# A change to a kernel

A Trainium2 kernel in raw Bass. Each change is traced through the code before it is run; then its result is given, and at the end why.

## The inputs

From the reference program:

~~~python
D_MODEL = 1024
BATCH = 1
SEQ = 512
DEPTH = 1
CHUNK = 64
Q_BLOCK = 128
N_HEADS = 8
HEAD_DIM = 64
ATTN_WIDTH = N_HEADS * 2 * HEAD_DIM
POOL_WINDOWS = (2, 4, 8, 16)
POOL_GROUP = 128
N_POOL_GROUPS = len(POOL_WINDOWS)
POOL_WIDTH = N_POOL_GROUPS * POOL_GROUP
IN_WIDTH = 3 * ATTN_WIDTH + POOL_WIDTH
N_BRANCHES = 2
N_BUCKETS = 32
MAX_DISTANCE = 128
MEM_LEN = 256
X_HEADS = 4
X_HEAD_DIM = D_MODEL // X_HEADS
N_EXPERTS = 32
TOP_K = 4
D_FF = D_MODEL
SWIGLU_ALPHA = 1.702
SWIGLU_LIMIT = 7.0
MOE_BLOCK = 128
EPS = 1e-6
kernel_name = "hybrid_diffattn_pool_moe_chunk_causal"
_drawn_inputs = setup_inputs
def setup_inputs(seed: int = 0) -> dict:
    key = jax.random.key(seed)
    ks = iter(jax.random.split(key, 40))
    L = DEPTH
    f32 = jnp.float32
    def nrm(shape, scale):
        return jax.random.normal(next(ks), shape, f32) * scale
    def gain(shape):
        return 1.0 + nrm(shape, 0.05)
    return {
        "x": nrm((BATCH, SEQ, D_MODEL), 1.0),
        "mem": nrm((BATCH, MEM_LEN, D_MODEL), 1.0),
        "norm_mix_g": gain((L, D_MODEL)),
        "w_in": nrm((L, D_MODEL, IN_WIDTH), D_MODEL ** -0.5),
        "lambda_q1": nrm((L, HEAD_DIM), 0.1),
        "lambda_k1": nrm((L, HEAD_DIM), 0.1),
        "lambda_q2": nrm((L, HEAD_DIM), 0.1),
        "lambda_k2": nrm((L, HEAD_DIM), 0.1),
        "rel_bias": nrm((N_BUCKETS, N_HEADS), 0.5),
        "subln_g": gain((L, 2 * HEAD_DIM)),
        "w_attn_up": nrm((L, ATTN_WIDTH, D_MODEL), ATTN_WIDTH ** -0.5),
        "pool_mix": nrm((L, N_POOL_GROUPS, POOL_GROUP, POOL_GROUP), POOL_GROUP ** -0.5),
        "pool_scale": 1.0 + nrm((L, POOL_WIDTH), 0.1),
        "w_pool_up": nrm((L, POOL_WIDTH, D_MODEL), POOL_WIDTH ** -0.5),
        "w_gate": nrm((L, D_MODEL, N_BRANCHES * D_MODEL), D_MODEL ** -0.5),
        "b_gate": nrm((L, N_BRANCHES * D_MODEL), 0.1),
        "w_out": nrm((L, D_MODEL, D_MODEL), D_MODEL ** -0.5),
        "norm_x_g": gain((L, D_MODEL)),
        "norm_mem_g": gain((L, D_MODEL)),
        "w_xq": nrm((L, D_MODEL, D_MODEL), D_MODEL ** -0.5),
        "w_xkv": nrm((L, D_MODEL, 2 * D_MODEL), D_MODEL ** -0.5),
        "w_xo": nrm((L, D_MODEL, D_MODEL), D_MODEL ** -0.5),
        "norm_ffn_g": gain((L, D_MODEL)),
        "w_router": nrm((L, D_MODEL, N_EXPERTS), D_MODEL ** -0.5),
        "b_router": nrm((L, N_EXPERTS), 0.01),
        "w_gu": nrm((L, N_EXPERTS, D_MODEL, 2 * D_FF), D_MODEL ** -0.5),
        "b_gu": nrm((L, N_EXPERTS, 2 * D_FF), 0.01),
        "w_down": nrm((L, N_EXPERTS, D_FF, D_MODEL), D_FF ** -0.5),
        "b_down": nrm((L, N_EXPERTS, D_MODEL), 0.01),
        "final_norm_g": gain((D_MODEL,)),
    }
def setup_inputs(seed=0):
    import zlib
    import numpy as np
    out = dict(_drawn_inputs(seed))
    spreads = {}
    factors = {'norm_x_g': 4.396, 'b_gu': 8.0, 'b_down': 8.0}
    for name, (base, spread) in spreads.items():
        noise = np.random.default_rng([zlib.crc32(name.encode()), seed]).standard_normal(out[name].shape)
        drawn = base * np.exp(spread * noise) if base else spread * noise
        out[name] = __import__('jax').numpy.asarray(drawn.astype(out[name].dtype))
    for name, factor in factors.items():
        out[name] = (out[name] * factor).astype(out[name].dtype)
    return out
~~~

## The kernel

This version passes the check below. Parts that the changes do not touch are left out, as marked.

~~~python
import math
from contextlib import ExitStack
import concourse.bass as bass
from concourse import mybir
from concourse.alu_op_type import AluOpType as ALU
F32 = mybir.dt.float32
F32R = mybir.dt.float32r
BF16 = mybir.dt.bfloat16
I32 = mybir.dt.int32
U32 = mybir.dt.uint32
ACT = mybir.ActivationFunctionType
AX = mybir.AxisListType
P = 128
D = 1024
KT = D // P
T = 512
TT = T // P
HEADS = 8
HD = 64
WINDOWS = (2, 4, 8, 16)
PAD = 16
CHUNK = 64
MEM = 256
XH = 4
E = 32
TOPK = 4
CAP = 96
EXTRA = T * TOPK // CAP
BLOCKS = E + EXTRA + 1
EPS = 1e-6
LAM_INIT = 0.8 - 0.6 * math.exp(0.0)
RELW = 640
NEG = -1e30
LIMIT = 7.0
ALPHA = 1.702
RING = 4
RAWS = 6
QTS = (0, 3, 1, 2)
UW = 2048
KB = 1024
SB0 = 16512
GROUPS = [("u", 1, 2, "dve"), ("q", 2, 2, "act"), ("k", 2, 2, "act"), ("v", 2, 2, "act"),
# ... lines 43 to 48 left out
    def __init__(self, name, c, index, first_unit, units, emptier, order):
        self.name, self.c, self.index = name, c, index
        self.first_unit, self.units = first_unit, units
        self.end_unit = first_unit + units
        self.emptier = emptier
        self.emptied = order + 1
        self.bank = 4 * (index % 2)
def plan_chunks():
    chunks, unit, emptied = [], 0, {"act": 0, "dve": 0}
    for name, n, units, emptier in GROUPS:
        for _ in range(n):
            c = sum(ch.name == name for ch in chunks)
            chunks.append(Chunk(name, c, len(chunks), unit, units, emptier, emptied[emptier]))
            unit += units
            emptied[emptier] += 1
    return chunks, unit
CHUNKS, DENSE_UNITS = plan_chunks()
assert DENSE_UNITS % RING == 0
OF = {name: [c for c in CHUNKS if c.name == name] for name, *_ in GROUPS}
VEC_ROWS = (("norm_mix_g", 8), ("norm_x_g", 8), ("norm_mem_g", 8), ("norm_ffn_g", 8), ("b_gate", 16),
            ("pool_scale", 4), ("subln_g", 1))
def bucket(rel):
    n = abs(rel)
    large = min(8 + sum(n * n >= 64 * 2 ** j for j in range(1, 9)), 15)
    return (16 if rel > 0 else 0) + (n if n < 8 else large)
def bucket_runs():
    runs = []
    for c in range(RELW):
        b = bucket(c - (T - 1))
        if runs and runs[-1][0] == b:
            runs[-1][2] = c + 1
        else:
            runs.append([b, c, c + 1])
    return runs
BUCKET_RUNS = bucket_runs()
def vec_column(name):
    at = 0
    for n, rows in VEC_ROWS:
        if n == name:
            return at
        at += rows
    raise KeyError(name)
def build(nc, A, out):
    with ExitStack() as ctx:
        def at(name, kb, shape, dt=F32):
            return nc.alloc_sbuf_tensor_at(name, shape, dt, offset=SB0 + int(kb * KB))
        small_at = [204 * KB]
        def small(name, shape, dt=F32):
            size = 4 if dt != BF16 else 2
            for n in shape[1:]:
                size *= n
            here = small_at[0]
            small_at[0] += (size + 31) // 32 * 32
            assert SB0 + small_at[0] <= 229344, name
            return nc.alloc_sbuf_tensor_at(name, shape, dt, offset=SB0 + here)
        def sem(name):
            return ctx.enter_context(nc.semaphore(name))
# ... lines 106 to 129 left out
        X = at("X", 160, [P, TT, D])
# ... lines 131 to 152 left out
        bias3 = at("bias3", 176, [96, 3 * D], BF16)
        btmp = at("btmp", 184, [96, 3 * D], BF16)
        junk_ffn = at("junk_ffn", 192, [P, D])
        gain_ffn = at("gain_ffn", 128, [P, D])
        gain_out = at("gain_out", 132, [P, D])
        xg = at("xg", 96, [CAP, D])
        xhi = at("xhi", 100, [P, KT, CAP], F32R)
        xlo = at("xlo", 104, [P, KT, CAP], F32R)
        glu = at("glu", 108, [CAP, D])
        sig = at("sig", 112, [CAP, D])
        lin = at("lin", 116, [CAP, D])
        hid = at("hid", 120, [CAP, D])
        ahi = at("ahi", 124, [P, KT, CAP], F32R)
        alo = at("alo", 136, [P, KT, CAP], F32R)
        ybuf = at("ybuf", 140, [CAP, D])
        added = at("added", 0, [P, TT, D])
        mark = at("mark", 183.0625, [1, 2])
# ... lines 170 to 185 left out
        def later(name, shape, dt=F32):
            size = 4 if dt != BF16 else 2
            for n in shape[1:]:
                size *= n
            here = late[0]
            late[0] += (size + 31) // 32 * 32
            return nc.alloc_sbuf_tensor_at(name, shape, dt, offset=SB0 + here)
        sel_gu = at("sel_gu", 182, [3 * E, CAP], BF16)
        sel_dn = at("sel_dn", 182.25, [3 * E, CAP], BF16)
        pick = at("pick", 182.5, [96, E], BF16)
        idx_cur = at("idx_cur", 182.75, [CAP, 1], I32)
        ycur = at("ycur", 183, [CAP, 2], I32)
# ... lines 198 to 200 left out
        ctl = at("ctl", 183.5, [1, EXTRA + 1], I32)
        entry = at("entry", 183.875, [P, TT * TOPK, 2], I32)
        tokf = at("tokf", 183.6875, [P, TT])
        first_idx = at("first_idx", 183.75, [CAP, 2], I32)
        logit = later("logit", [P, TT, E])
        top8 = later("top8", [P, TT, 8])
        topi = later("topi", [P, TT, 8], U32)
# ... lines 208 to 227 left out
        over_base = at("over_base", 148.5, [P, E])
        iota_j = at("iota_j", 148.75, [P, EXTRA])
        iota_s = at("iota_s", 150, [P, CAP])
        first_sel = at("first_sel", 140, [P, 2, TT, CAP])
        brt = at("brt", 149, [P, E])
        esum = at("esum", 149.25, [P, 2, TT])
        biasrep = at("biasrep", 152, [P, HEADS, RELW])
# ... lines 235 to 240 left out
        ps = ctx.enter_context(nc.psum_tensor("ps", [P, 8, 512], F32))
        hf_rows = nc.dram_tensor("hf_rows", [T + CAP, D], F32, kind="Internal").ap()
        slot_table = nc.dram_tensor("slot_table", [CAP * BLOCKS, 2], I32, kind="Internal").ap()
        moe_rows = nc.dram_tensor("moe_rows", [T + CAP, D], F32, kind="Internal").ap()
        bias_rows = nc.dram_tensor("bias_rows", [HEADS, P, RELW], F32, kind="Internal").ap()
        raw_landed = [sem(f"raw_landed{i}") for i in range(RAWS)]
        hi_done, lo_done, unit_used = sem("hi_done"), sem("lo_done"), sem("unit_used")
# ... lines 248 to 277 left out
        rlT_ps, rlT_ready = sem("rlT_ps"), sem("rlT_ready")
        first_sel_ready, first_ps, first_ready = sem("first_sel_ready"), sem("first_ps"), sem("first_ready")
        zeros_ready = sem("zeros_ready")
        idx_copied, gathered, x_turned, x_hi, x_ready = (
            sem(n) for n in ("idx_copied", "gathered", "x_turned", "x_hi", "x_ready"))
        sel_gu_ready, sel_dn_ready, gu_biased, dn_biased = (
            sem(n) for n in ("sel_gu_ready", "sel_dn_ready", "gu_biased", "dn_biased"))
        glu_ready, gu_read, sig_ready, t_ready, hid_ready, a_turned, a_hi, a_ready = (
            sem(n) for n in ("glu_ready", "gu_read", "sig_ready", "t_ready", "hid_ready", "a_turned",
# ... lines 287 to 292 left out
        NORM_X, NORM_MEM, NORM_HX, NORM_FFN, NORM_OUT = range(5)
        SQ_BEFORE = {NORM_X: 0, NORM_MEM: TT, NORM_HX: TT + 2, NORM_FFN: 2 * TT + 2}
        W = {"q": (A["w_in"][0], 0), "k": (A["w_in"][0], D), "v": (A["w_in"][0], 2 * D), "u": (A["w_in"][0], 3 * D),
# ... lines 296 to 298 left out
        UNITS = [(ch, h) for ch in CHUNKS for h in range(ch.units)]
        MAIN, TAIL = DENSE_UNITS - 4, DENSE_UNITS
        STEPS = HEADS * TT
        def landed(u):
            return 16 * (u // RING + 1)
        def moe_landed(m):
            dense_loads = DENSE_UNITS // RING if m % RAWS < RING else 0
            return 16 * (dense_loads + m // RAWS + 1)
# ... lines 307 to 311 left out
            def dense_unit(u):
                ch, half = UNITS[u]
                w, col = W[ch.name]
                if u >= RING:
                    sp.wait_ge(lo_done, u - RING + 1)
                src = w[half * 512:half * 512 + 512, col + ch.c * 512:col + ch.c * 512 + 512]
                dst = raw[:, u % RING, :].rearrange("p (k n) -> p k n", k=4)
                sp.dma_start(dst, src.rearrange("(k p) n -> p k n", p=P)).then_inc(raw_landed[u % RING], 16)
            for u in range(DENSE_UNITS):
                dense_unit(u)
            def gate_up_unit(e, k, m, lo_value=None):
                src = A["w_gu"][0][bass.ds(e, 1), k * P:(k + 1) * P, :].rearrange("a p n -> p (a n)")
                if lo_value is not None:
                    sp.wait_ge(lo_done, lo_value)
                sp.dma_start(raws[m % RAWS], src).then_inc(raw_landed[m % RAWS], 16)
            def down_unit(e, j, m, lo_value):
                src = A["w_down"][0][bass.ds(e, 1), 2 * j * P:(2 * j + 2) * P, :].rearrange(
                    "a (k p) n -> p (a k) n", p=P)
                sp.wait_ge(lo_done, lo_value)
                sp.dma_start(raws[m % RAWS].rearrange("p (k n) -> p k n", k=2), src
                             ).then_inc(raw_landed[m % RAWS], 16)
# ... lines 333 to 363 left out
        def _(pool):
# ... lines 365 to 424 left out
            g.iota(tokf[:, :], [[P, TT]], base=0, channel_multiplier=1,
                   allow_small_or_imprecise_dtypes=True).then_inc(late_const, 1)
            g.iota(iota_s[:, :], [[1, CAP]], base=0, channel_multiplier=0,
                   allow_small_or_imprecise_dtypes=True).then_inc(late_const, 1)
            g.memset(pick[:, :], 1.0).then_inc(const_step, 1)
            for n in range(3):
                pool.wait_ge(const_step, 4 + n)
# ... lines 432 to 435 left out
            pool.dma_start(slot_table.rearrange("(s b) a -> s (b a)", b=BLOCKS), empty[:, :, :].rearrange("s b a -> s (b a)")
                           ).then_inc(table_zeroed, 16)
            def gather(block_column, copied, turned_before):
                pool.wait_ge(table_in, 16)
                pool.wait_ge(x_turned, turned_before)
                g.tensor_copy(idx_cur[:, :], slots[:, bass.ds(block_column, 1), 0]).then_inc(idx_copied, 1)
                pool.wait_ge(rows_zeroed, 16 * (TT + 2))
                pool.wait_ge(hf_stored, 16 * TT)
                pool.wait_ge(idx_copied, copied)
                g.indirect_dma_start(out=xg[:, :], out_offset=None, in_=hf_rows,
                                     in_offset=bass.IndirectOffsetOnAxis(ap=idx_cur[:, :], axis=0)
                                     ).then_inc(gathered, 16)
            def select(sel, e, ready, biased=None, used=None):
                pool.wait_ge(const_step, 7)
                if used is not None:
                    pool.wait_ge(biased, used)
                g.tensor_copy(sel[:, :], pick[:, bass.ds(e, 1)].broadcast_to([3 * E, CAP])).then_inc(ready, 1)
            def add_rows(block_column, ready, before=None):
                if before is not None:
                    pool.wait_ge(y_added, before)
                g.tensor_copy(ycur[:, :], slots[:, bass.ds(block_column, 1), :].rearrange("s b a -> s (b a)")
                              ).then_inc(ycur_ready, 1)
                pool.wait_ge(rows_zeroed, 16 * (TT + 2))
                pool.wait_ge(y_copied, ready)
                pool.wait_ge(ycur_ready, ready)
                g.tensor_tensor(mark[:, 0:1], ident[0:1, 0:1], ident[0:1, 1:2], ALU.add)
                g.indirect_dma_start(out=moe_rows, out_offset=bass.IndirectOffsetOnAxis(ap=ycur[:, 0:1], axis=0),
                                     in_=ybuf[:, :], in_offset=None, compute_op=ALU.add).then_inc(y_added, 16)
            def gather_first(e):
                pool.wait_ge(first_ready, e + 1)
                g.indirect_dma_start(out=xg[:, :], out_offset=None, in_=hf_rows,
                                     in_offset=bass.IndirectOffsetOnAxis(ap=first_idx[:, e:e + 1], axis=0)
                                     ).then_inc(gathered, 16)
            select(sel_gu, 0, sel_gu_ready)
            select(sel_dn, 0, sel_dn_ready)
            pool.wait_ge(hf_stored, 16 * TT)
            gather_first(0)
            pool.wait_ge(x_turned, 1)
            gather_first(1)
            select(sel_gu, 1, sel_gu_ready, gu_biased, 1)
            pool.wait_ge(table_zeroed, 16)
            pool.wait_ge(dest_ready, 1)
            pool.wait_ge(gate_ready, 1)
            for n in range(TT * TOPK):
                g.indirect_dma_start(
                    out=slot_table, out_offset=bass.IndirectOffsetOnAxis(ap=dest[:, n:n + 1], axis=0),
                    in_=entry[:, n, :], in_offset=None).then_inc(table_filled, 16)
            pool.wait_ge(table_filled, 16 * TT * TOPK)
            pool.dma_start(slots[:, :, :].rearrange("s b a -> s (b a)"), slot_table.rearrange("(s b) a -> s (b a)", b=BLOCKS)
                           ).then_inc(table_in, 16)
            gather(2, 1, 2)
            select(sel_dn, 1, sel_dn_ready, dn_biased, 1)
            select(sel_gu, 2, sel_gu_ready, gu_biased, 2)
            gather(3, 2, 3)
# ... lines 490 to 511 left out
        def _(act):
            s = nc.scalar
            prepared = [0]
            def prep(u):
                act.wait_ge(raw_landed[u % RING], landed(u))
                if u >= RING:
                    act.wait_ge(unit_used, u - RING + 1)
                s.activation(whi[:, u % RING, :], raw[:, u % RING, :], ACT.Copy).then_inc(hi_done, 1)
            def prep_to(end):
                while prepared[0] < min(end, DENSE_UNITS + RING):
                    prep(prepared[0])
                    prepared[0] += 1
            def squares(which, tiles, src, junk):
                for t in tiles:
                    if t > 0:
                        act.wait_ge(sq_done, SQ_BEFORE[which] + t)
                    s.activation(junk, src(t), ACT.Square, accum_out=stat[:, which, t:t + 1]).then_inc(sq_done, 1)
            def turn_evac(turn, base, hi, gcol):
                for k in range(KT):
                    act.wait_ge(turned, KT * turn + k + 1)
                    s.activation(hi[:, k, :], ps[:, (base + k) % 8, :], ACT.Copy, scale=vecT[:, gcol + k:gcol + k + 1]
                                 ).then_inc(turn_hi, 1)
            def read_chunk(ch, tile, last=4, extra=None, held_back=0):
                act.wait_ge(unit_used, ch.end_unit)
                if extra:
                    act.wait_ge(*extra)
                for i in range(last):
                    ins = tile(i, ps[:, ch.bank + i, :])
                ins.then_inc(act_emptied, 1)
                prep_to(ch.end_unit + RING - held_back)
# ... lines 542 to 610 left out
            def gate1_evac(ch):
                read_chunk(ch, lambda i, b: s.activation(
                    gate1[:, 4 * ch.c + i, :], b, ACT.Sigmoid,
                    bias=vecT[:, bg + 8 + 4 * ch.c + i:bg + 8 + 4 * ch.c + i + 1]))
# ... lines 615 to 642 left out
            def cross_out(h):
                for j in range(2):
                    act.wait_ge(xo_ps, 2 * h + j + 1)
                    s.activation(oThi[:, 2 * h + j, :], ps[:, 4 + j, :], ACT.Copy).then_inc(xo_hi, 1)
# ... lines 647 to 669 left out
            for t in range(TT):
                act.wait_ge(hf_ready, t + 1)
                act.dma_start(hf_rows[t * P:(t + 1) * P, :], hf_tile[t]).then_inc(hf_stored, 16)
            for k in range(KT):
                act.wait_ge(hfT_ps, k + 1)
                s.activation(hfT[:, k, :], ps[:, (OF["xo"][0].bank + k) % 8, :], ACT.Copy).then_inc(hfT_ready, 1)
            act.wait_ge(rlT_ps, 1)
            s.activation(logitT[:, :], ps[0:E, OF["xo"][0].bank, :], ACT.Copy).then_inc(rlT_ready, 1)
            prep_to(DENSE_UNITS + RING)
            act.wait_ge(top_sub, 1)
            s.activation(gatew[:, :], gatew[:, :], ACT.Exp).then_inc(top_exp, 1)
            def hi(m, raw_value, used_value):
                act.wait_ge(raw_landed[m % RAWS], raw_value)
                act.wait_ge(unit_used, used_value)
                s.activation(whi[:, m % RING, :], raws[m % RAWS], ACT.Copy).then_inc(hi_done, 1)
            def gate(i1):
                act.wait_ge(glu_ready, i1)
                s.activation(sig[:, :], glu[:, :], ACT.Sigmoid, scale=ALPHA).then_inc(sig_ready, 1)
            def x_part(i1):
                act.wait_ge(x_turned, i1)
                s.activation(xhi[:, :, :], ps[:, 6:8, :].rearrange("p b (k n) -> p (b k) n", n=P)[:, :, 0:CAP], ACT.Copy
                             ).then_inc(x_hi, 1)
            def a_part(i1):
                act.wait_ge(a_turned, i1)
                s.activation(ahi[:, :, :], ps[:, 6:8, :].rearrange("p b (k n) -> p (b k) n", n=P)[:, :, 0:CAP], ACT.Copy
                             ).then_inc(a_hi, 1)
            def weigh(i1, used_value):
                act.wait_ge(ycur_ready, i1)
                act.wait_ge(unit_used, used_value)
                s.activation(ybuf[:, :], ps[0:CAP, 4:6, :].rearrange("p b n -> p (b n)"), ACT.Copy, scale=ycur[:, 1:2].bitcast(F32)
                             ).then_inc(y_copied, 1)
            U = DENSE_UNITS
            x_part(1)
            for j in range(4, 12):
                if j == 11:
                    gate(1)
                    x_part(2)
                hi(j, moe_landed(j), U + j - RING + 1)
            def block(i, last=False):
                for j in range(4, 12):
                    if j == 7:
                        a_part(i + 0)
                    hi(j + 8, 32 * i + (moe_landed(j + 8) - 32), 12 * i + (MAIN + j - RING + 1))
                gate(i + 1)
                x_part(i + 2)
                for j in range(12, 16):
                    if last and j == 13:
                        a_part(i + 1)
                    hi(j + 8, 32 * i + (moe_landed(j + 8) - 32), 12 * i + (MAIN + j - RING + 1))
                weigh(i + 0, 12 * i + (MAIN + 12))
# ... lines 720 to 742 left out
        def _(dve):
# ... lines 744 to 746 left out
            def link(ins):
                links[0] += 1
                ins.then_inc(chain, 1)
                dve.wait_ge(chain, links[0])
            def prep_to(end):
                while prepared[0] < min(end, DENSE_UNITS + RING):
                    u = prepared[0]
                    dve.wait_ge(hi_done, u + 1)
                    v_.tensor_tensor(wlo[:, u % RING, :], raw[:, u % RING, :], whi[:, u % RING, :].bitcast(F32),
                                     ALU.subtract).then_inc(lo_done, 1)
                    prepared[0] += 1
            def rstd(sums, width):
                n = sums.shape[-1]
                y, t = newton[:, 0, 0:n], newton[:, 1, 0:n]
                link(v_.tensor_scalar(sums, sums, 1.0 / width, EPS, ALU.mult, ALU.add))
                link(v_.tensor_scalar(y.bitcast(I32), sums.bitcast(I32), -0.5, float(0x5F3759DF), ALU.mult, ALU.add))
                for step in range(3):
                    link(v_.scalar_tensor_tensor(out=t, in0=y, scalar=-0.5, in1=y, op0=ALU.mult, op1=ALU.mult))
                    link(v_.tensor_tensor(t, t, sums, ALU.mult))
                    link(v_.scalar_tensor_tensor(out=sums if step == 2 else y, in0=t, scalar=1.5, in1=y, op0=ALU.add,
                                                 op1=ALU.mult))
            def norm(which, tiles, dst, src):
                dve.wait_ge(sq_done, SQ_BEFORE[which] + tiles[-1] + 1)
                rstd(stat[:, which, tiles[0]:tiles[-1] + 1], D)
                for t in tiles:
                    v_.tensor_scalar(dst(t), src(t), stat[:, which, t:t + 1], None, ALU.mult).then_inc(norm_ready, 1)
            def turn_evac(turn, base, hi, lo, gcol, ks=range(KT)):
                for k in ks:
                    dve.wait_ge(turn_hi, KT * turn + k + 1)
                    v_.scalar_tensor_tensor(out=lo[:, k, :], in0=ps[:, (base + k) % 8, :], scalar=vecT[:, gcol + k:gcol + k + 1],
                                            in1=hi[:, k, :].bitcast(F32), op0=ALU.mult, op1=ALU.subtract
                                            ).then_inc(turn_lo, 1)
# ... lines 779 to 913 left out
            def residual(half, ch, first_done, count):
                if half == 0:
                    dve.wait_ge(first_done, count)
                else:
                    dve.wait_ge(unit_used, ch.end_unit)
                for i in range(2):
                    x = X[:, 2 * half + i, :]
                    ins = v_.tensor_tensor(x, ps[:, ch.bank + 2 * i:ch.bank + 2 * i + 2, :].rearrange(
                        "p b n -> p (b n)"), x, ALU.add)
                ins.then_inc(dve_emptied, 1)
# ... lines 924 to 930 left out
            def cross_out(h):
                for j in range(2):
                    dve.wait_ge(xo_hi, 2 * h + j + 1)
                    v_.tensor_tensor(oTlo[:, 2 * h + j, :], ps[:, 4 + j, :], oThi[:, 2 * h + j, :].bitcast(F32),
                                     ALU.subtract).then_inc(xo_lo, 1)
# ... lines 936 to 956 left out
            link(v_.tensor_tensor(braw[:, :], braw[:, :], btmp[:, :], ALU.subtract))
            v_.tensor_copy(bias3[2 * E:3 * E, :], braw[2 * E:3 * E, :]).then_inc(bias3_ready, 1)
            dve.wait_ge(gains_in, 48)
            for half in range(2):
# ... lines 961 to 969 left out
            def lo(m, hi_value):
                dve.wait_ge(hi_done, hi_value)
                v_.tensor_tensor(wlo[:, m % RING, :], raws[m % RAWS], whi[:, m % RING, :].bitcast(F32),
                                 ALU.subtract).then_inc(lo_done, 1)
            def x_part(i1):
                dve.wait_ge(x_hi, i1)
                v_.tensor_tensor(xlo[:, :, :], ps[:, 6:8, :].rearrange("p b (k n) -> p (b k) n", n=P)[:, :, 0:CAP],
                                 xhi[:, :, :].bitcast(F32), ALU.subtract).then_inc(x_ready, 1)
            def a_part(i1):
                dve.wait_ge(a_hi, i1)
                v_.tensor_tensor(alo[:, :, :], ps[:, 6:8, :].rearrange("p b (k n) -> p (b k) n", n=P)[:, :, 0:CAP],
                                 ahi[:, :, :].bitcast(F32), ALU.subtract).then_inc(a_ready, 1)
            def gate(i1, used_value):
                dve.wait_ge(unit_used, used_value)
                v_.tensor_scalar(glu[:, :], ps[0:CAP, 0:2, :].rearrange("p b n -> p (b n)"), LIMIT, None, ALU.min
                                 ).then_inc(glu_ready, 1)
                v_.tensor_scalar(lin[:, :], ps[0:CAP, 2:4, :].rearrange("p b n -> p (b n)"), LIMIT, -LIMIT, ALU.min,
                                 ALU.max).then_inc(gu_read, 1)
                dve.wait_ge(glu_ready, i1)
                dve.wait_ge(gu_read, i1)
                v_.scalar_tensor_tensor(out=lin[:, :], in0=lin[:, :], scalar=1.0, in1=glu[:, :], op0=ALU.add,
                                        op1=ALU.mult).then_inc(t_ready, 1)
                dve.wait_ge(t_ready, i1)
                dve.wait_ge(sig_ready, i1)
                v_.tensor_tensor(hid[:, :], lin[:, :], sig[:, :], ALU.mult).then_inc(hid_ready, 1)
            dve.wait_ge(rl_ps, 1)
# ... lines 996 to 1004 left out
            v_.tensor_tensor(gw, top8[:, :, 0:TOPK], top8[:, :, 0:1].broadcast_to([P, TT, TOPK]),
                             ALU.subtract).then_inc(top_sub, 1)
            link(v_.tensor_copy(topif[:, :, :], topi[:, :, 0:TOPK]))
            dve.wait_ge(late_const, 7)
# ... lines 1009 to 1015 left out
            dve.wait_ge(rank_ps, 1)
            link(v_.tensor_copy(rank[:, :, :], ps[:, 1, 0:TT * E].rearrange("p (t e) -> p t e", t=TT)))
            dve.wait_ge(hf_stored, 16 * TT)
            for e in range(2):
                for t in range(TT):
                    v_.tensor_scalar(first_sel[:, e, t, :], iota_s[:, :], rank[:, t, e:e + 1], chosen[:, t, e:e + 1],
                                     ALU.is_equal, ALU.mult).then_inc(first_sel_ready, 1)
            for e in range(2):
                dve.wait_ge(first_ps, e + 1)
                v_.tensor_copy(first_idx[:, e:e + 1], ps[0:CAP, 3 + e, 0:1]).then_inc(first_ready, 1)
            dve.wait_ge(count_ps, 1)
            for i in range(2):
                v_.memset(extra[i][:, 0:16], 0.0)
            link(v_.tensor_copy(counts[:, :], ps[:, 5, 0:E]))
            own = base
            link(v_.tensor_scalar(own[:, :], counts[:, :], float(CAP), None, ALU.is_gt))
            for j in range(2, (T - 1) // CAP + 1):
                link(v_.scalar_tensor_tensor(out=own[:, :], in0=counts[:, :], scalar=float(j * CAP), in1=own[:, :],
# ... lines 1034 to 1067 left out
            v_.tensor_tensor(entry[:, :, 1].bitcast(F32).rearrange("p (t k) -> p t k", t=TT), gw,
                             esum[:, 1, :].unsqueeze(2).broadcast_to([P, TT, TOPK]), ALU.mult).then_inc(gate_ready, 1)
            link(v_.tensor_tensor(tail_le[:, :, :], upto[:, 16:].unsqueeze(1).broadcast_to([P, EXTRA, E]),
                                  iota_j[:, :].unsqueeze(2).broadcast_to([P, EXTRA, E]), ALU.is_le))
# ... lines 1072 to 1074 left out
            v_.tensor_copy(ctl[0:1, :], ctlf[0:1, :]).then_inc(ctl_ready, 1)
            U = DENSE_UNITS
            for j in range(4, 12):
                if j == 10:
                    gate(1, U + 8)
                    x_part(2)
                lo(j, U + j + 1)
            def block(i, last=False):
                for j in range(4, 12):
                    if j == 7:
                        a_part(i + 0)
                    lo(j + 8, 12 * i + (MAIN + j + 1))
                gate(i + 1, 12 * i + (MAIN + 8))
                x_part(i + 2)
                for j in range(12, 16):
                    if last and j == 13:
                        a_part(i + 1)
                    lo(j + 8, 12 * i + (MAIN + j + 1))
# ... lines 1093 to 1116 left out
        def _(pe):
            t_ = nc.tensor
            def split_product(dst, first, second, start, stop):
                t_.matmul(dst, first[0], second[0], start=start, stop=False)
                t_.matmul(dst, first[0], second[1], start=False, stop=False)
                return t_.matmul(dst, first[1], second[0], start=False, stop=stop)
            def free_banks(ch):
                if ch.index >= 2:
                    old = CHUNKS[ch.index - 2]
                    pe.wait_ge(act_emptied if old.emptier == "act" else dve_emptied, old.emptied)
# ... lines 1127 to 1169 left out
            def turn(base, src, ready, before, done, second=None):
                for pair in range(2):
                    for k0 in (0, KT // 2):
                        if pair == 0 and k0 and second is not None:
                            pe.wait_ge(*second)
                        for t in (2 * pair, 2 * pair + 1):
                            pe.wait_ge(ready, before + t + 1)
                            for k in range(k0, k0 + KT // 2):
                                tr = t_.transpose(ps[:, (base + k) % 8, t * P:(t + 1) * P],
                                                  src[t][:, k * P:(k + 1) * P], ident[:, :])
                                if t == TT - 1:
                                    tr.then_inc(done, 1)
# ... lines 1182 to 1201 left out
            def logits(st):
                h, qt = st // TT, QTS[st % TT]
                n = P * (qt + 1)
                if st >= 2:
                    pe.wait_ge(z_ready, 2 * (st - 1))
                for m in range(2):
                    mm = t_.matmul(ps[:, 2 * (st % 2) + m, 0:n], qa[m * HD:(m + 1) * HD, h, qt * P:(qt + 1) * P],
                                   kT[m * HD:(m + 1) * HD, h, 0:n], start=True, stop=True)
                mm.then_inc(logits_ps, 1)
# ... lines 1211 to 1270 left out
            def cross_logits(st):
                h, qt = st // TT, st % TT
                if st >= 2:
                    pe.wait_ge(xexp, st - 1)
                for j in range(2):
                    mm = t_.matmul(ps[:, st % 2, 0:MEM], qxT[:, 2 * h + j, qt * P:(qt + 1) * P], kxT[:, 2 * h + j, :],
                                   start=j == 0, stop=j == 1)
                mm.then_inc(xl_ps, 1)
# ... lines 1279 to 1308 left out
            ROUTER, TURNED = OF["xo"][0].bank, OF["xo"][0].bank + 1
            for k in range(KT):
                pe.wait_ge(hfT_ready, k + 1)
                mm = t_.matmul(ps[0:E, ROUTER, :], wr[:, k, :], hfT[:, k, :], start=k == 0, stop=k == KT - 1)
            mm.then_inc(rlT_ps, 1)
            pe.wait_ge(rlT_ready, 1)
            for t in range(TT):
# ... lines 1316 to 1320 left out
                    t_.matmul(ps[:, 1, t * E:(t + 1) * E], ones[:, :], chosenb[:, b, :], start=b == 0, stop=False)
                mm = t_.matmul(ps[:, 1, t * E:(t + 1) * E], lower[:, :], chosenb[:, t, :], start=t == 0, stop=True)
            mm.then_inc(rank_ps, 1)
            for e in range(2):
                for t in range(TT):
                    pe.wait_ge(first_sel_ready, TT * e + t + 1)
                    mm = t_.matmul(ps[0:CAP, 3 + e, 0:1], first_sel[:, e, t, :], tokf[:, t:t + 1], start=t == 0,
                                   stop=t == TT - 1)
                mm.then_inc(first_ps, 1)
            for t in range(TT):
                mm = t_.matmul(ps[:, 5, 0:E], ones[:, :], chosenb[:, t, :], start=t == 0, stop=t == TT - 1)
            mm.then_inc(count_ps, 1)
            def turn_x(i1, free=None):
                pe.wait_ge(gathered, 16 * i1)
                if free is not None:
                    pe.wait_ge(a_ready, free)
                for k in range(KT):
                    tr = t_.transpose(ps[:, 6 + k // 4, k % 4 * P:k % 4 * P + CAP], xg[:, k * P:(k + 1) * P],
                                      ident[0:CAP, 0:CAP])
                tr.then_inc(x_turned, 1)
            def turn_a(i1, free):
                pe.wait_ge(hid_ready, i1)
                pe.wait_ge(x_ready, free)
                for k in range(KT):
                    tr = t_.transpose(ps[:, 6 + k // 4, k % 4 * P:k % 4 * P + CAP], hid[:, k * P:(k + 1) * P],
                                      ident[0:CAP, 0:CAP])
                tr.then_inc(a_turned, 1)
            def gate_up(i1, first_lo, free=None, halfway=None):
                pe.wait_ge(sel_gu_ready, i1)
                if free is not None:
                    pe.wait_ge(gu_read, free)
                for n in range(4):
                    mm = t_.matmul(ps[0:CAP, n, :], sel_gu[:, :], bias3[:, n * 512:(n + 1) * 512], start=True, stop=False)
                mm.then_inc(gu_biased, 1)
                pe.wait_ge(x_ready, i1)
                for k in range(KT):
                    if k == KT // 2 and halfway is not None:
                        turn_a(*halfway)
                    slot = k % RING
                    pe.wait_ge(lo_done, first_lo + k)
                    for a, w in ((xhi, whi), (xhi, wlo), (xlo, whi)):
                        for n in range(4):
                            mm = t_.matmul(ps[0:CAP, n, :], a[:, k, :], w[:, slot, n * 512:(n + 1) * 512], start=False,
                                           stop=k == KT - 1 and a is xlo)
                    mm.then_inc(unit_used, 1)
            def down(i1, first_lo, free=None):
                pe.wait_ge(sel_dn_ready, i1)
                if free is not None:
                    pe.wait_ge(y_copied, free)
                for n in range(2):
                    mm = t_.matmul(ps[0:CAP, 4 + n, :], sel_dn[:, :], bias3[:, 2 * D + n * 512:2 * D + (n + 1) * 512],
                                   start=True, stop=False)
                mm.then_inc(dn_biased, 1)
                pe.wait_ge(a_ready, i1)
                for j in range(4):
                    pe.wait_ge(lo_done, first_lo + j)
                    for kk in range(2):
                        k = 2 * j + kk
                        for a, w in ((ahi, whi), (ahi, wlo), (alo, whi)):
                            for n in range(2):
                                c = kk * D + n * 512
                                mm = t_.matmul(ps[0:CAP, 4 + n, :], a[:, k, :], w[:, j, c:c + 512], start=False,
                                               stop=k == KT - 1 and a is alo)
                    mm.then_inc(unit_used, 1)
            U = DENSE_UNITS
            turn_x(1)
            gate_up(1, U + 1)
            turn_x(2)
            with pe.Fori(1, E) as i:
                gate_up(i + 1, 12 * i + (MAIN + 1), i + 0, (i + 0, i + 1))
                turn_x(i + 2, i + 0)
                down(i + 0, 12 * i + (MAIN + 9))
            turn_a(E, E + 1)
# ... lines 1394 to 1401 left out
INPUTS = ["x", "mem", "norm_mix_g", "w_in", "lambda_q1", "lambda_k1", "lambda_q2", "lambda_k2", "rel_bias",
# ... lines 1403 to 1405 left out
def shape_constants(np):
    means = np.array([[1.0 / min(t + 1, w) for w in WINDOWS for t in range(PAD)]], np.float32)
    return {"first_means": means}
def kernel(**inputs):
# ... lines 1410 to 1414 left out
    for name, a in list(((n, inputs[n]) for n in INPUTS)) + list(shape_constants(np).items()):
        a = np.ascontiguousarray(a)
        arrays[f"in_{name}"] = a
        handles[name] = nc.dram_tensor(f"in_{name}", a.shape, mybir.dt.from_np(a.dtype), kind="ExternalInput").ap()
    out = nc.dram_tensor("out", (1, T, D), F32, kind="ExternalOutput").ap()
# ... lines 1420 to 1423 left out
~~~

## The check

Each version is built for the chip and then run in the instruction-level simulator with its race detector on. The run must end, and the outputs must be finite and agree with the reference within bounds. A version can fail by a data race, a semaphore race, a deadlock, NaN or inf, wrong values, a read of memory that it has not written, or a refusal by the build. The simulator fills memory that was never written with NaN and refuses most reads of bytes that still belong to an earlier tile.

## Change 1, to the kernel above

~~~diff
--- before.py
+++ after.py
@@ -35,6 +35,7 @@
 ALPHA = 1.702
 RING = 4
 RAWS = 6
+FIRST = 3
 QTS = (0, 3, 1, 2)
 UW = 2048
 KB = 1024
@@ -156,14 +157,14 @@
         gain_ffn = at("gain_ffn", 128, [P, D])
         gain_out = at("gain_out", 132, [P, D])
         xg = at("xg", 96, [CAP, D])
-        xhi = at("xhi", 100, [P, KT, CAP], F32R)
-        xlo = at("xlo", 104, [P, KT, CAP], F32R)
+        xhi = at("xhi", 100, [P, KT, P], F32R)
+        xlo = at("xlo", 104, [P, KT, P], F32R)
         glu = at("glu", 108, [CAP, D])
         sig = at("sig", 112, [CAP, D])
         lin = at("lin", 116, [CAP, D])
         hid = at("hid", 120, [CAP, D])
-        ahi = at("ahi", 124, [P, KT, CAP], F32R)
-        alo = at("alo", 136, [P, KT, CAP], F32R)
+        ahi = at("ahi", 124, [P, KT, P], F32R)
+        alo = at("alo", 136, [P, KT, P], F32R)
         ybuf = at("ybuf", 140, [CAP, D])
         added = at("added", 0, [P, TT, D])
         mark = at("mark", 183.0625, [1, 2])
@@ -190,8 +191,8 @@
             here = late[0]
             late[0] += (size + 31) // 32 * 32
             return nc.alloc_sbuf_tensor_at(name, shape, dt, offset=SB0 + here)
-        sel_gu = at("sel_gu", 182, [3 * E, CAP], BF16)
-        sel_dn = at("sel_dn", 182.25, [3 * E, CAP], BF16)
+        sel_gu = at("sel_gu", 182, [3 * E, P], BF16)
+        sel_dn = at("sel_dn", 182.25, [3 * E, P], BF16)
         pick = at("pick", 182.5, [96, E], BF16)
         idx_cur = at("idx_cur", 182.75, [CAP, 1], I32)
         ycur = at("ycur", 183, [CAP, 2], I32)
@@ -201,7 +202,7 @@
         ctl = at("ctl", 183.5, [1, EXTRA + 1], I32)
         entry = at("entry", 183.875, [P, TT * TOPK, 2], I32)
         tokf = at("tokf", 183.6875, [P, TT])
-        first_idx = at("first_idx", 183.75, [CAP, 2], I32)
+        first_idx = at("first_idx", 183.75, [CAP, FIRST], I32)
         logit = later("logit", [P, TT, E])
         top8 = later("top8", [P, TT, 8])
         topi = later("topi", [P, TT, 8], U32)
@@ -228,7 +229,7 @@
         over_base = at("over_base", 148.5, [P, E])
         iota_j = at("iota_j", 148.75, [P, EXTRA])
         iota_s = at("iota_s", 150, [P, CAP])
-        first_sel = at("first_sel", 140, [P, 2, TT, CAP])
+        first_sel = at("first_sel", 116, [P, FIRST, TT, CAP])
         brt = at("brt", 149, [P, E])
         esum = at("esum", 149.25, [P, 2, TT])
         biasrep = at("biasrep", 152, [P, HEADS, RELW])
@@ -280,6 +281,7 @@
         zeros_ready = sem("zeros_ready")
         idx_copied, gathered, x_turned, x_hi, x_ready = (
             sem(n) for n in ("idx_copied", "gathered", "x_turned", "x_hi", "x_ready"))
+        pads_zeroed = sem("pads_zeroed")
         sel_gu_ready, sel_dn_ready, gu_biased, dn_biased = (
             sem(n) for n in ("sel_gu_ready", "sel_dn_ready", "gu_biased", "dn_biased"))
         glu_ready, gu_read, sig_ready, t_ready, hid_ready, a_turned, a_hi, a_ready = (
@@ -449,7 +451,7 @@
                 pool.wait_ge(const_step, 7)
                 if used is not None:
                     pool.wait_ge(biased, used)
-                g.tensor_copy(sel[:, :], pick[:, bass.ds(e, 1)].broadcast_to([3 * E, CAP])).then_inc(ready, 1)
+                g.tensor_copy(sel[:, 0:CAP], pick[:, bass.ds(e, 1)].broadcast_to([3 * E, CAP])).then_inc(ready, 1)
             def add_rows(block_column, ready, before=None):
                 if before is not None:
                     pool.wait_ge(y_added, before)
@@ -466,13 +468,24 @@
                 g.indirect_dma_start(out=xg[:, :], out_offset=None, in_=hf_rows,
                                      in_offset=bass.IndirectOffsetOnAxis(ap=first_idx[:, e:e + 1], axis=0)
                                      ).then_inc(gathered, 16)
+            g.memset(sel_gu[:, CAP:], 0.0).then_inc(pads_zeroed, 1)
+            g.memset(sel_dn[:, CAP:], 0.0).then_inc(pads_zeroed, 1)
             select(sel_gu, 0, sel_gu_ready)
             select(sel_dn, 0, sel_dn_ready)
             pool.wait_ge(hf_stored, 16 * TT)
+            pool.wait_ge(rlT_ps, 1)
+            for operand in (xhi, xlo, ahi, alo):
+                g.memset(operand[:, :, CAP:].bitcast(F32), 0.0).then_inc(pads_zeroed, 1)
             gather_first(0)
             pool.wait_ge(x_turned, 1)
             gather_first(1)
             select(sel_gu, 1, sel_gu_ready, gu_biased, 1)
+            pool.wait_ge(first_ready, 3)
+            g.tensor_copy(idx_cur[:, :], first_idx[:, 2:3]).then_inc(idx_copied, 1)
+            pool.wait_ge(x_turned, 2)
+            pool.wait_ge(idx_copied, 1)
+            g.indirect_dma_start(out=xg[:, :], out_offset=None, in_=hf_rows,
+                                 in_offset=bass.IndirectOffsetOnAxis(ap=idx_cur[:, :], axis=0)).then_inc(gathered, 16)
             pool.wait_ge(table_zeroed, 16)
             pool.wait_ge(dest_ready, 1)
             pool.wait_ge(gate_ready, 1)
@@ -483,7 +496,6 @@
             pool.wait_ge(table_filled, 16 * TT * TOPK)
             pool.dma_start(slots[:, :, :].rearrange("s b a -> s (b a)"), slot_table.rearrange("(s b) a -> s (b a)", b=BLOCKS)
                            ).then_inc(table_in, 16)
-            gather(2, 1, 2)
             select(sel_dn, 1, sel_dn_ready, dn_biased, 1)
             select(sel_gu, 2, sel_gu_ready, gu_biased, 2)
             gather(3, 2, 3)
@@ -687,11 +699,11 @@
                 s.activation(sig[:, :], glu[:, :], ACT.Sigmoid, scale=ALPHA).then_inc(sig_ready, 1)
             def x_part(i1):
                 act.wait_ge(x_turned, i1)
-                s.activation(xhi[:, :, :], ps[:, 6:8, :].rearrange("p b (k n) -> p (b k) n", n=P)[:, :, 0:CAP], ACT.Copy
+                s.activation(xhi[:, :, 0:CAP], ps[:, 6:8, :].rearrange("p b (k n) -> p (b k) n", n=P)[:, :, 0:CAP], ACT.Copy
                              ).then_inc(x_hi, 1)
             def a_part(i1):
                 act.wait_ge(a_turned, i1)
-                s.activation(ahi[:, :, :], ps[:, 6:8, :].rearrange("p b (k n) -> p (b k) n", n=P)[:, :, 0:CAP], ACT.Copy
+                s.activation(ahi[:, :, 0:CAP], ps[:, 6:8, :].rearrange("p b (k n) -> p (b k) n", n=P)[:, :, 0:CAP], ACT.Copy
                              ).then_inc(a_hi, 1)
             def weigh(i1, used_value):
                 act.wait_ge(ycur_ready, i1)
@@ -701,9 +713,10 @@
             U = DENSE_UNITS
             x_part(1)
             for j in range(4, 12):
+                if j == 8:
+                    x_part(2)
                 if j == 11:
                     gate(1)
-                    x_part(2)
                 hi(j, moe_landed(j), U + j - RING + 1)
             def block(i, last=False):
                 for j in range(4, 12):
@@ -973,12 +986,12 @@
                                  ALU.subtract).then_inc(lo_done, 1)
             def x_part(i1):
                 dve.wait_ge(x_hi, i1)
-                v_.tensor_tensor(xlo[:, :, :], ps[:, 6:8, :].rearrange("p b (k n) -> p (b k) n", n=P)[:, :, 0:CAP],
-                                 xhi[:, :, :].bitcast(F32), ALU.subtract).then_inc(x_ready, 1)
+                v_.tensor_tensor(xlo[:, :, 0:CAP], ps[:, 6:8, :].rearrange("p b (k n) -> p (b k) n", n=P)[:, :, 0:CAP],
+                                 xhi[:, :, 0:CAP].bitcast(F32), ALU.subtract).then_inc(x_ready, 1)
             def a_part(i1):
                 dve.wait_ge(a_hi, i1)
-                v_.tensor_tensor(alo[:, :, :], ps[:, 6:8, :].rearrange("p b (k n) -> p (b k) n", n=P)[:, :, 0:CAP],
-                                 ahi[:, :, :].bitcast(F32), ALU.subtract).then_inc(a_ready, 1)
+                v_.tensor_tensor(alo[:, :, 0:CAP], ps[:, 6:8, :].rearrange("p b (k n) -> p (b k) n", n=P)[:, :, 0:CAP],
+                                 ahi[:, :, 0:CAP].bitcast(F32), ALU.subtract).then_inc(a_ready, 1)
             def gate(i1, used_value):
                 dve.wait_ge(unit_used, used_value)
                 v_.tensor_scalar(glu[:, :], ps[0:CAP, 0:2, :].rearrange("p b n -> p (b n)"), LIMIT, None, ALU.min
@@ -1016,17 +1029,20 @@
             dve.wait_ge(rank_ps, 1)
             link(v_.tensor_copy(rank[:, :, :], ps[:, 1, 0:TT * E].rearrange("p (t e) -> p t e", t=TT)))
             dve.wait_ge(hf_stored, 16 * TT)
-            for e in range(2):
+            for e in range(FIRST):
                 for t in range(TT):
                     v_.tensor_scalar(first_sel[:, e, t, :], iota_s[:, :], rank[:, t, e:e + 1], chosen[:, t, e:e + 1],
                                      ALU.is_equal, ALU.mult).then_inc(first_sel_ready, 1)
-            for e in range(2):
+            def first_index(e, bank):
                 dve.wait_ge(first_ps, e + 1)
-                v_.tensor_copy(first_idx[:, e:e + 1], ps[0:CAP, 3 + e, 0:1]).then_inc(first_ready, 1)
+                v_.tensor_copy(first_idx[:, e:e + 1], ps[0:CAP, bank, 0:1]).then_inc(first_ready, 1)
+            first_index(0, 3)
+            first_index(1, 4)
             dve.wait_ge(count_ps, 1)
             for i in range(2):
                 v_.memset(extra[i][:, 0:16], 0.0)
             link(v_.tensor_copy(counts[:, :], ps[:, 5, 0:E]))
+            first_index(2, 4)
             own = base
             link(v_.tensor_scalar(own[:, :], counts[:, :], float(CAP), None, ALU.is_gt))
             for j in range(2, (T - 1) // CAP + 1):
@@ -1075,9 +1091,10 @@
             v_.tensor_copy(ctl[0:1, :], ctlf[0:1, :]).then_inc(ctl_ready, 1)
             U = DENSE_UNITS
             for j in range(4, 12):
+                if j == 8:
+                    x_part(2)
                 if j == 10:
                     gate(1, U + 8)
-                    x_part(2)
                 lo(j, U + j + 1)
             def block(i, last=False):
                 for j in range(4, 12):
@@ -1321,15 +1338,19 @@
                     t_.matmul(ps[:, 1, t * E:(t + 1) * E], ones[:, :], chosenb[:, b, :], start=b == 0, stop=False)
                 mm = t_.matmul(ps[:, 1, t * E:(t + 1) * E], lower[:, :], chosenb[:, t, :], start=t == 0, stop=True)
             mm.then_inc(rank_ps, 1)
-            for e in range(2):
+            def first_slots(e, bank):
                 for t in range(TT):
                     pe.wait_ge(first_sel_ready, TT * e + t + 1)
-                    mm = t_.matmul(ps[0:CAP, 3 + e, 0:1], first_sel[:, e, t, :], tokf[:, t:t + 1], start=t == 0,
+                    mm = t_.matmul(ps[0:CAP, bank, 0:1], first_sel[:, e, t, :], tokf[:, t:t + 1], start=t == 0,
                                    stop=t == TT - 1)
                 mm.then_inc(first_ps, 1)
+            first_slots(0, 3)
+            first_slots(1, 4)
             for t in range(TT):
                 mm = t_.matmul(ps[:, 5, 0:E], ones[:, :], chosenb[:, t, :], start=t == 0, stop=t == TT - 1)
             mm.then_inc(count_ps, 1)
+            pe.wait_ge(first_ready, 2)
+            first_slots(2, 4)
             def turn_x(i1, free=None):
                 pe.wait_ge(gathered, 16 * i1)
                 if free is not None:
@@ -1350,17 +1371,17 @@
                 if free is not None:
                     pe.wait_ge(gu_read, free)
                 for n in range(4):
-                    mm = t_.matmul(ps[0:CAP, n, :], sel_gu[:, :], bias3[:, n * 512:(n + 1) * 512], start=True, stop=False)
+                    mm = t_.matmul(ps[:, n, :], sel_gu[:, :], bias3[:, n * 512:(n + 1) * 512], start=True, stop=False)
                 mm.then_inc(gu_biased, 1)
                 pe.wait_ge(x_ready, i1)
                 for k in range(KT):
                     if k == KT // 2 and halfway is not None:
-                        turn_a(*halfway)
+                        halfway()
                     slot = k % RING
                     pe.wait_ge(lo_done, first_lo + k)
                     for a, w in ((xhi, whi), (xhi, wlo), (xlo, whi)):
                         for n in range(4):
-                            mm = t_.matmul(ps[0:CAP, n, :], a[:, k, :], w[:, slot, n * 512:(n + 1) * 512], start=False,
+                            mm = t_.matmul(ps[:, n, :], a[:, k, :], w[:, slot, n * 512:(n + 1) * 512], start=False,
                                            stop=k == KT - 1 and a is xlo)
                     mm.then_inc(unit_used, 1)
             def down(i1, first_lo, free=None):
@@ -1368,7 +1389,7 @@
                 if free is not None:
                     pe.wait_ge(y_copied, free)
                 for n in range(2):
-                    mm = t_.matmul(ps[0:CAP, 4 + n, :], sel_dn[:, :], bias3[:, 2 * D + n * 512:2 * D + (n + 1) * 512],
+                    mm = t_.matmul(ps[:, 4 + n, :], sel_dn[:, :], bias3[:, 2 * D + n * 512:2 * D + (n + 1) * 512],
                                    start=True, stop=False)
                 mm.then_inc(dn_biased, 1)
                 pe.wait_ge(a_ready, i1)
@@ -1379,15 +1400,15 @@
                         for a, w in ((ahi, whi), (ahi, wlo), (alo, whi)):
                             for n in range(2):
                                 c = kk * D + n * 512
-                                mm = t_.matmul(ps[0:CAP, 4 + n, :], a[:, k, :], w[:, j, c:c + 512], start=False,
+                                mm = t_.matmul(ps[:, 4 + n, :], a[:, k, :], w[:, j, c:c + 512], start=False,
                                                stop=k == KT - 1 and a is alo)
                     mm.then_inc(unit_used, 1)
             U = DENSE_UNITS
             turn_x(1)
-            gate_up(1, U + 1)
-            turn_x(2)
+            pe.wait_ge(pads_zeroed, 6)
+            gate_up(1, U + 1, halfway=lambda: turn_x(2))
             with pe.Fori(1, E) as i:
-                gate_up(i + 1, 12 * i + (MAIN + 1), i + 0, (i + 0, i + 1))
+                gate_up(i + 1, 12 * i + (MAIN + 1), i + 0, lambda: turn_a(i + 0, i + 1))
                 turn_x(i + 2, i + 0)
                 down(i + 0, 12 * i + (MAIN + 9))
             turn_a(E, E + 1)
~~~

### Trace

1. Hunks in order.
- `FIRST = 3`.
- `xhi`, `xlo`, `ahi`, `alo` widen to [P, KT, P].
- `sel_gu`, `sel_dn` widen to [96, P].
- `first_idx` becomes [CAP, 3].
- `first_sel` moves to KiB 116, shape [P, 3, TT, CAP].
- New semaphore `pads_zeroed`.
- Pool `select` writes `sel[:, 0:CAP]`.
- Pool: six pad memsets, a wait on `rlT_ps`, a third gather through `idx_cur`.
- Pool: `gather(2, 1, 2)` removed.
- Act `x_part`/`a_part` write columns 0:CAP.
- Act: `x_part(2)` moves from j == 11 to j == 8.
- DVE `x_part`/`a_part` write columns 0:CAP.
- DVE: three `first_sel` groups; `first_index(2, 4)` reads bank 4.
- DVE: `x_part(2)` moves from j == 10 to j == 8.
- PE: `first_slots(2, 4)` after `first_ready` 2.
- PE: `gate_up`/`down` write 128 partitions; `halfway` is a callable; `turn_x(2)` runs inside `gate_up(1)`.

2. Do the widened tiles overlap? `xhi` is 8·128·4 = 4096 bytes, KiB 100 to 104; `xlo` 104 to 108; `ahi` 124 to 128; `alo` 136 to 140. Each ends where the next tile begins. `sel_gu` is 128·2 = 256 bytes, exactly the 0.25 KiB before `sel_dn`, and `sel_dn` ends at `pick` (182.5). `first_idx` is 12 bytes of the 128 before `entry`. All fit.

3. `first_sel` is 3·4·96·4 = 4608 bytes, KiB 116 to 120.5, over `lin` and 512 bytes of `hid`. `lin` is first written in DVE `gate(1, U + 8)`, after `unit_used` reaches U+8 from PE matmuls that follow `first_slots(2, 4)`. `hid` is written later in that same function. The reuse is ordered. What occupied KiB 116 earlier is left out.

4. The pads. Pool posts 2 + 4 = 6 increments; PE runs `pe.wait_ge(pads_zeroed, 6)` before the first `gate_up`, so columns 96:128 are zero under their own names before any matmul reads them. The memsets target SBUF from GpSimd, which is legal. Act and DVE write only columns 0:96. The earlier tenants of those bytes are left out; `hf_stored` and `rlT_ps` guard the four later memsets.

5. Bank 4 reuse. `first_slots(1, 4)` posts `first_ps` = 2; DVE `first_index(1, 4)` reads and posts `first_ready` = 2; PE waits for 2, rewrites bank 4, posts `first_ps` = 3; `first_index(2, 4)` waits `e + 1` = 3. `count_ps` is posted before the PE wait, so DVE reaches `first_index(2, 4)` without a cycle. `first_sel_ready` for e = 2 is 9 to 12, matching twelve increments. Closed.

6. The third gather. The removed `gather(2, 1, 2)` carried waits on `table_in` 16, `x_turned` 2, `rows_zeroed`, `hf_stored`, `idx_copied` 1. The replacement keeps `x_turned` 2 and `idx_copied` 1, posts `idx_copied` once and `gathered` once (to 48), and `hf_stored` was waited earlier. `table_in` is not needed, since the indices come from `first_idx[:, 2:3]`, and `gather(3, 2, 3)` still waits on it. The `rows_zeroed` wait is gone; the DMAs that post it are left out. Counts for `gather(3, 2, 3)` (`idx_copied` 2) agree.

7. Does the earlier pool wait on `x_turned` 2 deadlock? It now precedes the table fill. `turn_x(2)` runs at k = 4 of `gate_up(1, U + 1)`, after waits `lo_done` ≥ U+1..U+4 for k = 0..3. Those come from `prep_to(DENSE_UNITS + RING)` on both engines. `gathered` 32 needs `x_turned` 1 and `first_ready` 2, both earlier. No cycle up to `turn_x(2)`.

8. PE sequence in `gate_up(1)` with real counts. After k, `unit_used` = U+k+1. k = 0..3 read `xhi[:, 0..3, :]`, `xlo[:, 0..3, :]`. At k = 4, `halfway()` transposes the second block's `xg` into banks 6 and 7 and posts `x_turned` = 2. Banks 6:8 are free, because `pe.wait_ge(x_ready, 1)` came first. Then k = 4..7 wait `lo_done` ≥ U+5..U+8 and read `xhi[:, 4..7, :]` and `xlo[:, 4..7, :]`.

9. Act sequence. `hi(j)` waits `unit_used` ≥ U+j−3: j = 4 waits U+1, j = 5 U+2, j = 6 U+3, j = 7 U+4. At j = 8, before `hi(8)`, comes `x_part(2)`: `act.wait_ge(x_turned, 2)`, then the activation writes `xhi[:, :, 0:CAP]`, all eight k slices.

10. Is that write ordered after PE's reads of `xhi[:, 4..7]`? Act has seen `unit_used` U+4 (k = 0..3 finished) and `x_turned` 2, posted by a transpose issued before k = 4. Neither covers k = 4..7; that would need `unit_used` ≥ U+8. The first act wait that reaches U+5 is in `hi(8)`, after the write. The Trainium skill, "Trainium Architecture — The Big Picture", states that engines run independently and that only a semaphore orders their accesses to the same memory. In the passing code `turn_x(2)` stood after the whole of `gate_up(1, U + 1)`, so `x_turned` 2 implied all eight k trips were done (the Trainium skill, "PSUM — Partial Sum Buffer": matmuls start and complete in program order). Moving the transpose to k = 4 removes that implication.

11. Is it ordered the other way? PE k = 4 waits `lo_done` ≥ U+5, from DVE `lo(4)` after `hi(4)`; k = 7 waits U+8, from `lo(7)` after `hi(7)`. All of these precede `x_part(2)` on act and DVE, so PE never waits on `x_hi` 2 or `x_ready` 2 before reading. Nothing orders the write and the reads in either direction, and this holds on every schedule: a write-after-read hazard on `xhi`. When `x_turned` hits 2, PE has 48 matmuls of 512 columns left, while act needs at most `hi(7)` before the overwrite, so the accesses overlap in time as well.

12. DVE has the same gap. `x_part(2)` at j = 8 follows `lo(7)` and waits only `x_hi` 2; it writes `xlo[:, :, 0:CAP]`, read by k = 4..7 through `(xlo, whi)`. Before the change it followed `gate(1, U + 8)`, whose `dve.wait_ge(unit_used, U + 8)` covered those reads. That cover is gone.

13. Does the reordered prologue hang? `hi(8)` waits U+5, `hi(11)` U+8, `gate(1)` waits `glu_ready` 1 from DVE j = 10, which needs U+8, needing only `lo(7)`. `lo(8)`, `lo(9)` need `hi(8)`, `hi(9)`, both before act's `gate(1)`. The chain completes.

14. Loop trips. i = 1: `gate_up(2, …)` waits `x_ready` 2, calls `turn_a(1, 2)` at k = 4, then `turn_x(3, 1)` waits `gathered` 48. The lambda is invoked within the same trip, with the arguments of the old tuple; i = 31 likewise gives `turn_a(31, 32)`. There `x_part(i + 2)` follows a `turn_x` issued after the full `gate_up`, so the loop is ordered. Outputs `ps[:, n, :]` have 128 partitions, matching 128 stationary columns; rows 96:128 are zeros nobody reads.

15. Weighing. No printed line points to a refusal by the build, an unwritten read or a deadlock. The unordered overwrite of `xhi` by act `x_part(2)` against PE's k = 4..7 reads is certain on every schedule, with the `xlo` overwrite right behind it. Wrong values for expert 0 would follow but show only at the end. The forecast is a data race on `xhi`, met in the first `gate_up`.

Verdict before the run: it fails with a data race (chance of passing: 3 in 100).

### Result

The version failed with a data race.

~~~text
RaceCondition: Single-core race (core 0)
WRITE(xhi_104) without proper synchronization with prior op READ(xhi_104) which is PE instruction #2775, but this WRITE is only synchronized with PE instructions through #2767.
Prior Instruction I-6703 :  PE Matmult out=[dt.float32@ps_set+1536:[[4096, 128], [1, 512]]] in=[dt.float32r@wlo_53_set+1536:[[8192, 128], [1, 512]], dt.float32r@xhi_104_set+512:[[1024, 128], [1, 128]]] start_tensor_calc=False stop_tensor_calc=False tile_size=(128, 128) tile_position=(0, 0) 
Current Instruction I-1734 : ACT Activation wait:S[x_turned]>=2 out=[dt.float32r@xhi_104_set:[[1024, 128], [128, 8], [1, 96]]] in=[dt.float32@ps_set+3072:[[4096, 128], [128, 8], [1, 96]], 0, 1, 0] func=ActivationFunctionType.Copy  update:S[x_hi]++1
~~~

## Trying a fix

Step 10 found this. The ACT write of `xhi_104` waits only for `x_turned` 2 and is covered through PE #2767; #2775 reads `xhi` at +512, thus k = 4, with `wlo`. Step 12's `xlo` write is the twin. Both need `unit_used` U+8 first, which each `gate(1)` supplies.

~~~diff
--- before.py
+++ after.py
@@ -714,8 +714,7 @@
             x_part(1)
             for j in range(4, 12):
-                if j == 8:
-                    x_part(2)
                 if j == 11:
                     gate(1)
+                    x_part(2)
                 hi(j, moe_landed(j), U + j - RING + 1)
             def block(i, last=False):
@@ -1092,8 +1091,7 @@
             U = DENSE_UNITS
             for j in range(4, 12):
-                if j == 8:
-                    x_part(2)
                 if j == 10:
                     gate(1, U + 8)
+                    x_part(2)
                 lo(j, U + j + 1)
             def block(i, last=False):
~~~

DVE passes `unit_used` U+8 before it posts `glu_ready` 1, and Act waits for that in `gate(1)`; both overwrites then follow all eight k trips. `hi(8)` to `hi(10)` stay ahead, so no cycle appears. The early `turn_x(2)`, the third gather and the pads remain. The cover on Act runs through DVE, and a fault in left-out tenants or in later trips could still show, so a pass is likely but not certain. Chance of passing: 87 in 100.

The patched version passed the check.

The pass confirms that the two moved `x_part(2)` calls close the reported race; no run tested the `xlo` move alone, and the patched version was not run on a chip. The patch cures the fault. It gives up the call at `j == 8` and puts both calls back after `gate(1)`, so on Act `x_part(2)` also follows the sigmoid, which the hazard does not need. The early `turn_x(2)`, the third gather and the pads stay. No printed line shows another place to mend.

## Why change 1 failed

The rule comes from the Trainium skill, "Trainium Architecture — The Big Picture": engines run independently, and only semaphores order their accesses. Before the change `turn_x(2)` followed the whole `gate_up`, so `x_turned` 2 covered all eight trips. A chip could be harmed too, since k = 4..7 can multiply expert 1's tokens by expert 0's weights.

The trace in hindsight. Steps 10 and 12 decided it, and both hold. Step 11 overstates one side point: no printed wait makes `hi(4)` to `hi(6)` finish before `x_turned` reaches 2, so act may need more than `hi(7)` before the overwrite; the hazard does not depend on this. The overlap in time claimed in step 11 was not measured. The second fault, on `xlo`, is real by the code, was reported by no run, and is closed in the patched version. Steps 3, 4 and 6 rested on left-out lines: the earlier tenants of KiB 116 and of the pad bytes, and the dropped `rows_zeroed` wait. The patch leaves those hunks alone and the patched version passed, so the simulator accepts them.

To carry over. When an instruction that posts a semaphore moves from after a matmul loop into its middle, list every writer that used that count as proof that the loop had finished. Check that each one is still ordered, by its own wait or through another engine's, after the last trip that reads its buffer.
